# A change to a kernel

A Trainium2 kernel in Tile for eight cores. Each change is traced through the code before it is run; then its result is given, and at the end why.

## The inputs

From the reference program:

~~~python
D_MODEL = 1024
BATCH = 1
SEQ = 1024
DEPTH = 1
N_HEADS = 8
N_KV_HEADS = 2
HEAD_DIM = 64
Q_WIDTH = N_HEADS * HEAD_DIM
KV_WIDTH = N_KV_HEADS * HEAD_DIM
ROPE_THETA = 500000.0
ROT_FRACTION = 4
IDX_HEADS = 8
IDX_DIM = 64
IDXQ_WIDTH = IDX_HEADS * IDX_DIM
TOPK_MAX = 256
Q_BLOCK = 128
CONV_DIM = 512
CONV_WIDTH = 3
N_BRANCHES = 2
IN_SPLIT_SIZES = (Q_WIDTH, KV_WIDTH, KV_WIDTH, IDXQ_WIDTH, IDX_DIM, IDX_HEADS,
                  CONV_DIM, CONV_DIM, CONV_DIM, N_BRANCHES * D_MODEL)
IN_WIDTH = Q_WIDTH + 2 * KV_WIDTH + IDXQ_WIDTH + IDX_DIM + IDX_HEADS + 3 * CONV_DIM + N_BRANCHES * D_MODEL
N_GROUPS = 4
EXPERTS_PER_GROUP = 8
N_EXPERTS = N_GROUPS * EXPERTS_PER_GROUP
EXPERT_TOPK = 2
D_EXPERT = 512
EXPERT_BLOCK = 128
LN_EPS = 1e-5
DEEPNORM_ALPHA = (2 * DEPTH) ** 0.25
DEEPNORM_BETA = (8 * DEPTH) ** -0.25
kernel_name = "hybrid_dsa_shortconv_hmoe_block"
_drawn_inputs = setup_float32
def setup_float32(seed: int = 0) -> dict:
    key = jax.random.key(0)
    ks = jax.random.split(key, 20)
    nrm = jax.random.normal
    L = DEPTH
    v_lo = Q_WIDTH + KV_WIDTH
    v_hi = v_lo + KV_WIDTH
    w_in = nrm(ks[1], (L, D_MODEL, IN_WIDTH), jnp.float32) * D_MODEL ** -0.5
    w_in = w_in.at[:, :, v_lo:v_hi].multiply(DEEPNORM_BETA)
    return {
        "x": nrm(ks[0], (BATCH, SEQ, D_MODEL), jnp.float32),
        "w_in": w_in,
        "gate_bias": 0.01 * nrm(ks[2], (L, N_BRANCHES * D_MODEL), jnp.float32),
        "w_attn_up": nrm(ks[3], (L, Q_WIDTH, D_MODEL), jnp.float32) * Q_WIDTH ** -0.5 * DEEPNORM_BETA,
        "w_conv_up": nrm(ks[4], (L, CONV_DIM, D_MODEL), jnp.float32) * CONV_DIM ** -0.5 * DEEPNORM_BETA,
        "conv_w": nrm(ks[5], (L, CONV_WIDTH, CONV_DIM), jnp.float32) * CONV_WIDTH ** -0.5,
        "w_out": nrm(ks[6], (L, D_MODEL, D_MODEL), jnp.float32) * D_MODEL ** -0.5 * DEEPNORM_BETA,
        "ln1_g": 1.0 + 0.02 * nrm(ks[7], (L, D_MODEL), jnp.float32),
        "ln1_b": 0.02 * nrm(ks[8], (L, D_MODEL), jnp.float32),
        "router_group_w": nrm(ks[9], (L, D_MODEL, N_GROUPS), jnp.float32) * D_MODEL ** -0.5,
        "router_group_b": 0.01 * nrm(ks[10], (L, N_GROUPS), jnp.float32),
        "router_expert_w": nrm(ks[11], (L, N_GROUPS, D_MODEL, EXPERTS_PER_GROUP), jnp.float32) * D_MODEL ** -0.5,
        "router_expert_b": 0.01 * nrm(ks[12], (L, N_GROUPS, EXPERTS_PER_GROUP), jnp.float32),
        "w_gate_e": nrm(ks[13], (L, N_EXPERTS, D_MODEL, D_EXPERT), jnp.float32) * D_MODEL ** -0.5,
        "w_up_e": nrm(ks[14], (L, N_EXPERTS, D_MODEL, D_EXPERT), jnp.float32) * D_MODEL ** -0.5,
        "w_down_e": nrm(ks[15], (L, N_EXPERTS, D_EXPERT, D_MODEL), jnp.float32) * D_EXPERT ** -0.5 * DEEPNORM_BETA,
        "ln2_g": 1.0 + 0.02 * nrm(ks[16], (L, D_MODEL), jnp.float32),
        "ln2_b": 0.02 * nrm(ks[17], (L, D_MODEL), jnp.float32),
    }
def setup_float32(seed=0):
    import zlib
    import numpy as np
    out = dict(_drawn_inputs(seed))
    spreads = {}
    factors = {'gate_bias': 41.528,
     'w_attn_up': 3.267,
     'router_group_b': 8.0,
     'router_expert_b': 21.19,
     'ln2_g': 8.152,
     'ln2_b': 8.206}
    for name, (base, spread) in spreads.items():
        noise = np.random.default_rng([zlib.crc32(name.encode()), seed]).standard_normal(out[name].shape)
        drawn = base * np.exp(spread * noise) if base else spread * noise
        out[name] = __import__('jax').numpy.asarray(drawn.astype(out[name].dtype))
    for name, factor in factors.items():
        out[name] = (out[name] * factor).astype(out[name].dtype)
    return out
def setup_inputs():
    return {k: jnp.asarray(v).astype(jnp.bfloat16) for k, v in setup_float32(0).items()}
~~~

## The kernel

This version passes the check below. Parts that the changes do not touch are left out, as marked.

~~~python
import numpy as np
import ml_dtypes
import concourse.bass as bass
import concourse.tile as tile
from concourse import mybir
F32 = mybir.dt.float32
BF = mybir.dt.bfloat16
I32 = mybir.dt.int32
ALU = mybir.AluOpType
ACTF = mybir.ActivationFunctionType
AX = mybir.AxisListType
GROUPS = [list(range(8))]
S = 1024
D = 1024
NH = 8
HD = 64
TOPK = 256
NR = 5
HS = 800
BIG = 2.0 ** 100
ALPHA = 2.0 ** 0.25
EPS = 1e-5
def input_shard_spec():
    ax = ("core_a", "core_b", "hbm")
    return {
        "w_gate_e": (None, ax, None, None),
        "w_up_e": (None, ax, None, None),
        "w_down_e": (None, ax, None, None),
    }
def _tables():
    half = 8
    inv = (500000.0 ** (-np.arange(half, dtype=np.float32) / half)).astype(np.float32)
    ang = np.arange(S, dtype=np.float32)[:, None] * inv[None, :]
    cos, sin = np.cos(ang), np.sin(ang)
    row = np.arange(S, dtype=np.float32)[:, None]
    n = row.astype(np.float64) + 1.0
    k = float(TOPK)
# ... lines 38 to 51 left out
def kernel(tc, ins, outs):
# ... lines 53 to 57 left out
    hg_d = nc.dram_tensor("hg_all", [S, D], BF)
    z_d = [nc.dram_tensor(f"z_part{i}", [S + 128, D // 2], BF) for i in range(2)]
    pid = nc.partition_id()
    from contextlib import ExitStack
    with ExitStack() as es:
        P1 = es.enter_context(tc.sbuf_pool(name="p1", bufs=1))
        W = es.enter_context(tc.sbuf_pool(name="wts", bufs=3))
        B8 = es.enter_context(tc.sbuf_pool(name="b8", bufs=2))
        F4 = es.enter_context(tc.sbuf_pool(name="f4", bufs=3))
        B2 = es.enter_context(tc.sbuf_pool(name="b2", bufs=6))
        WK = es.enter_context(tc.sbuf_pool(name="wk", bufs=2))
        PA = es.enter_context(tc.psum_pool(name="pa", bufs=2))
        PB = es.enter_context(tc.psum_pool(name="pb", bufs=4))
        def ps2():
            return PA.tile([128, 1024], F32, name="ps2", tag="ps2")
        def ps1():
            return PB.tile([128, 512], F32, name="ps1", tag="ps1")
        def ps1b():
            return PB.tile([128, 1024], BF, name="ps1b", tag="ps1")
        w_in = ins["w_in"][0].rearrange("(k p) c -> p k c", p=128)
        NQ = 1352
        w1 = W.tile([128, 8, 1536], BF, name="w1", tag="big")
        cst = P1.tile([128, 896], BF, name="cst")
        ident, ones, upper = cst[:, 0:128], cst[:, 128:256], cst[:, 256:384]
        x_own = P1.tile([128, D], BF, name="x_own")
        tab = P1.tile([128, 48], F32, name="tab")
        x_halo = P1.tile([2, D], BF, name="x_halo")
        nc.scalar.dma_start(out=cst[:, 0:128], in_=cst_d[:, 0:128])
        nc.sync.dma_start(out=w1[:, :, 512:768], in_=w_in[:, :, 512:768])
        nc.sync.dma_start(out=x_own[:], in_=ins["x"][0, bass.ds(pid * 128, 128), :])
        nc.sync.dma_start(out=w1[:, :, 1280:NQ], in_=w_in[:, :, 1280:NQ])
        nc.sync.dma_start(out=tab[:], in_=tab_d[bass.ds(pid * 128, 128), :])
        nc.sync.dma_start(out=x_halo[:], in_=ins["x"][0, bass.ds(((pid * 64 + 511) & 511) * 2, 2), :])
        nc.sync.dma_start(out=w1[:, :, 768:1280], in_=w_in[:, :, 768:1280])
        nc.sync.dma_start(out=cst[:, 128:896], in_=cst_d[:, 128:896])
        lnr = P1.tile([4, D], BF, name="lnr")
        for i, n in enumerate(["ln1_g", "ln1_b", "ln2_g", "ln2_b"]):
            nc.scalar.dma_start(out=lnr[i:i + 1, :], in_=ins[n][:, :])
        def after(d, a):
            tc.add_manual_dep(d.ins, a.ins.name, mybir.DependencyInfo(mybir.DependencyClass.Sync, mybir.DependencyReason.DATA), reason="pace")
            return d
        fil = P1.tile([128, 512], BF, name="fil")
        nc.vector.memset(fil[:], 0.0)
        def keep_warm(n, p, ref=None):
            w = p.shape[-1]
            for i in range(n):
                m = nc.tensor.matmul(p, lhsT=fil[:, 0:128], rhs=fil[:, 0:w], start=True, stop=True)
                if i == 0 and ref is not None:
                    after(m, ref)
        keep_warm(10, ps1()[:])
        xT = P1.tile([128, 8, 130], BF, name="xT")
        pt = ps1b()
# ... lines 110 to 112 left out
        def xk(k):
            return xT[:, k, 2:130]
        def proj(ps, segs, ref=None):
            for (o, lo, hi) in segs:
                for k in range(8):
                    mm = nc.tensor.matmul(ps[:, o:o + hi - lo], lhsT=xk(k), rhs=w1[:, k, lo:hi], start=(k == 0), stop=(k == 7))
                    if ref is not None and k == 0:
                        after(mm, ref)
            return mm
        def rope(ps, H, dst):
            v = ps.rearrange("p (h d) -> p h d", d=64)
            a = WK.tile([128, H, 16], F32, name=f"ropea{H}")
            b = WK.tile([128, H, 16], F32, name=f"ropeb{H}")
            nc.vector.tensor_tensor(a[:], v[:, :, 0:16], tab[:, 0:16].unsqueeze(1).to_broadcast([128, H, 16]), op=ALU.mult)
            nc.vector.tensor_tensor(b[:, :, 0:8], v[:, :, 8:16], tab[:, 16:24].unsqueeze(1).to_broadcast([128, H, 8]), op=ALU.mult)
            nc.vector.tensor_tensor(b[:, :, 8:16], v[:, :, 0:8], tab[:, 24:32].unsqueeze(1).to_broadcast([128, H, 8]), op=ALU.mult)
            nc.vector.tensor_tensor(dst[:, :, 0:16], a[:], b[:], op=ALU.add)
            nc.scalar.copy(dst[:, :, 16:64], v[:, :, 16:64])
        p_kv = ps1()
        proj(p_kv, [(0, 512, 640), (128, 1280, 1352), (200, 640, 768)])
        kr = P1.tile([128, 4, 64], BF, name="kr")
        rope(p_kv[:, 0:192], 3, kr[:, 0:3])
        nc.vector.tensor_copy(kr[:, 3], kr[:, 2])
        wi = P1.tile([128, 8], F32, name="wi")
        nc.vector.tensor_copy(wi[:], p_kv[:, 192:200])
        mine = P1.tile([128, 384], BF, name="mine")
        nc.scalar.copy(mine[:, 256:384], p_kv[:, 200:328])
        pk = ps1b()
        krf = kr[:].rearrange("p h d -> p (h d)")
# ... lines 142 to 148 left out
        every = P1.tile([128, 8, 384], BF, name="every")
        with tc.collective(replica_groups=GROUPS, shared_outs=[every[:]], sems=1) as cc:
            inc = cc.remote_dma_broadcast_einops(every[:], mine[:], remote_sem=cc.sems[0], repeat="R p f -> S p R f")
            cc.wait_inc(cc.sems[0], inc, acquire=[every[:]])
        iota_f = F4.tile([128, S], F32, name="iota_f", tag="f4")
        nc.gpsimd.iota(iota_f[:], pattern=[[1, S]], base=0, channel_multiplier=0, allow_small_or_imprecise_dtypes=True)
        iota_b = P1.tile([128, 128], BF, name="iota_b")
        ci = nc.vector.tensor_scalar(iota_b[:], iota_f[:, 0:128], -128.0, None, op0=ALU.add)
        after(ci, mine_i)
        iota_8 = P1.tile([128, 8], F32, name="iota_8")
        nc.gpsimd.iota(iota_8[:], pattern=[[1, 8]], base=0, channel_multiplier=0, allow_small_or_imprecise_dtypes=True)
        pid_i = P1.tile([128, 1], I32, name="part_i")
        nc.gpsimd.iota(pid_i[:], pattern=[[0, 1]], base=0, channel_multiplier=1)
        part_f = P1.tile([128, 1], F32, name="part_f")
        after(nc.vector.tensor_copy(part_f[:], pid_i[:]), mine_i)
        tr = P1.tile([128, 1], F32, name="tr")
        nc.vector.tensor_scalar(tr[:], part_f[:], 1024.0, None, op0=ALU.add)
        val = P1.tile([128, 8, 4, 4], BF, name="val")
        nc.gpsimd.memset(val[:], 1.0)
# ... lines 168 to 170 left out
        mhalf = P1.tile([128, 1], F32, name="mhalf")
        nc.gpsimd.memset(mhalf[:], -0.5)
        phalf = P1.tile([128, 1], F32, name="phalf")
        nc.gpsimd.memset(phalf[:], 0.5)
        cb = B2.tile([128, S], BF, name="cb", tag="b2")
        adm = B2.tile([128, S], BF, name="adm", tag="b2")
        ci = nc.vector.tensor_scalar(adm[:], iota_f[:], tab[:, 32:33], None, op0=ALU.is_le)
        after(ci, mine_i)
        ci = nc.vector.tensor_scalar(cb[:], iota_f[:], tab[:, 32:33], -BIG, op0=ALU.is_gt, op1=ALU.mult)
        after(ci, mine_i)
        def ln_rows(i0):
            lnb = P1.tile([128, 2, D], BF, name="lnb", tag="lnb")
            for i in range(2):
                pl = ps2()
                for hf in range(2):
                    nc.tensor.matmul(pl[:, 512 * hf:512 * hf + 512], lhsT=cst[0:4, i0 + i:i0 + i + 1].to_broadcast([4, 128]),
                                     rhs=lnr[:, 512 * hf:512 * hf + 512], start=True, stop=True)
                nc.scalar.copy(lnb[:, i], pl[:])
            return lnb
        ln1 = ln_rows(0)
        def bulk(o, i, ref=mine_i):
            after(nc.sync.dma_start(out=o, in_=i), ref)
        bulk(w1[:, :, 0:512], w_in[:, :, 0:512])
        rows = P1.tile([128, 128], BF, name="rows")
        nc.gpsimd.memset(rows[:], 0.0)
        bulk(rows[0:16, :], ins["gate_bias"][0].rearrange("(m p) -> m p", p=128))
        bulk(rows[16:28, :], ins["conv_w"][0].rearrange("w (k p) -> (w k) p", p=128))
        w2 = W.tile([128, 8, 1536], BF, name="w2", tag="big")
        for i in range(3):
            bulk(w2[:, :, 512 * i:512 * i + 512], w_in[:, :, 1352 + 512 * i:1864 + 512 * i])
        w3 = W.tile([128, 8, 1536], BF, name="w3", tag="big")
        w3b = W.tile([128, 8, 512], BF, name="w3b", tag="w8", bufs=1)
        wo = W.tile([128, 8, D], BF, name="wo", tag="w16", bufs=1)
# ... lines 204 to 206 left out
        wc = B8.tile([128, 4, D], BF, name="wc", tag="b8")
        bulk(wc[:], ins["w_conv_up"][0].rearrange("(k p) d -> p k d", p=128))
        wa = B8.tile([128, 4, D], BF, name="wa", tag="b8")
        wav = ins["w_attn_up"][0].rearrange("(s j p) d -> s p j d", s=2, j=4)
# ... lines 211 to 215 left out
        rwg = P1.tile([128, 8, 4], BF, name="rwg")
        bulk(rwg[:], ins["router_group_w"][0].rearrange("(p k) g -> p k g", k=8))
        rwe = P1.tile([128, 4, 64], BF, name="rwe")
        bulk(rwe[:], ins["router_expert_w"][0].rearrange("g (p k) e -> p g (k e)", k=8))
        rw = P1.tile([128, 8, 36], BF, name="rw")
# ... lines 221 to 223 left out
        rb = P1.tile([1, 36], BF, name="rb")
# ... lines 225 to 227 left out
        for e in range(4):
            if e < 3:
                t = W.tile([128, 12288], BF, name=f"we{e}", tag="big")
                wgu, wd = t[:, 0:8192], t[:, 8192:12288]
            else:
                wgu = W.tile([128, 8192], BF, name="we3", tag="w16", bufs=1)[:]
                wd = W.tile([128, 4096], BF, name="wd3", tag="w8", bufs=1)[:]
# ... lines 235 to 242 left out
        zt = B2.tile([128, D], BF, name="zt", tag="b2")
        nc.gpsimd.memset(zt[:], 0.0)
        def zero(z, ref):
            for i in range(0, 9, 2):
                n = min(2, 9 - i)
                bulk(z[128 * i:128 * i + 128 * n, :].rearrange("(a p) f -> p a f", p=128), zt[:, 0:512 * n].rearrange("p (a f) -> p a f", a=n), ref=ref)
        zero(z_d[0], mine_i)
        p_qi = ps1()
        proj(p_qi, [(0, 768, 1280)], ref=pk_i)
        qir = P1.tile([128, 8, 64], BF, name="qir")
        rope(p_qi[:], 8, qir[:])
        qiT = P1.tile([128, 8, 128], BF, name="qiT")
# ... lines 255 to 262 left out
        awi = P1.tile([128, 8], F32, name="awi")
        swi = P1.tile([128, 8], F32, name="swi")
        nc.vector.tensor_scalar(swi[:], wi[:], 0.0, 2.0, op0=ALU.is_ge, op1=ALU.mult)
        nc.vector.tensor_scalar(swi[:], swi[:], -1.0, None, op0=ALU.add)
        nc.vector.tensor_tensor(awi[:], wi[:], swi[:], op=ALU.mult)
        dsg = P1.tile([128, 8, 128], BF, name="dsg")
        for h in range(8):
            nc.vector.tensor_scalar(dsg[:, h], ident, swi[:, h:h + 1], None, op0=ALU.mult)
        p_sc = ps2()
        for half in range(2):
            blk = slice(4 * half, 4 * half + 4)
            osl = p_sc[:, 512 * half:512 * half + 512]
            rels = []
            for h in range(8):
                p_r = ps1()
                nc.tensor.matmul(p_r[:], lhsT=qiT[:, h, :], rhs=every[:, blk, 128:256], start=True, stop=True)
                rel = WK.tile([128, 512], BF, name="rel", tag="w1k", bufs=5)
# ... lines 280 to 287 left out
            idx_i = nc.tensor.matmul(osl, lhsT=dsg[:, 7], rhs=rels[7][:], start=False, stop=True)
            hsl = slice(512 * half, 512 * half + 512)
            if half == 0:
                scm = F4.tile([128, S], F32, name="scm", tag="f4")
                s1 = P1.tile([128, 2], F32, name="s1")
                s2 = P1.tile([128, 2], F32, name="s2")
                junk = B2.tile([128, S], BF, name="junk", tag="b2")
                junk2 = B2.tile([128, S], BF, name="junk2", tag="b2")
                sc = F4.tile([128, S], F32, name="sc", tag="f4")
# ... lines 297 to 299 left out
        jobs = []
        p_q = ps1()
        proj(p_q, [(0, 0, 512)], ref=idx_i)
        qf = F4.tile([128, S], F32, name="qf", tag="f4")
# ... lines 304 to 306 left out
        qr2 = P1.tile([128, 4, 2, 64], BF, name="qr2")
        qT = P1.tile([128, 8, 128], BF, name="qT")
        nc.gpsimd.memset(qT[:], 0.0)
        def q_job():
            nc.scalar.copy(qf[:, 0:512], p_q[:])
            nc.gpsimd.tensor_tensor(ra, qv4[:, :, 0:16], tab[:, 0:16].unsqueeze(1).to_broadcast([128, 8, 16]), op=ALU.mult)
            nc.gpsimd.tensor_tensor(rb_[:, :, 0:8], qv4[:, :, 8:16], tab[:, 16:24].unsqueeze(1).to_broadcast([128, 8, 8]), op=ALU.mult)
            nc.gpsimd.tensor_tensor(rb_[:, :, 8:16], qv4[:, :, 0:8], tab[:, 24:32].unsqueeze(1).to_broadcast([128, 8, 8]), op=ALU.mult)
            nc.gpsimd.tensor_tensor(qv4[:, :, 0:16], ra, rb_, op=ALU.add)
            nc.gpsimd.tensor_copy(qr2[:], qv4.rearrange("p (s j) d -> p j s d", s=2))
# ... lines 317 to 319 left out
        cw = P1.tile([128, 12], F32, name="cw")
        nc.scalar.copy(cw[:], ptr[:, 16:28])
        gT = P1.tile([128, 16, 128], BF, name="gT")
        convT = P1.tile([128, 4, 128], BF, name="convT")
        def conv_mm(m):
            pcv = ps1()
            for i, off in enumerate((0, 1024, 512)):
                for k in range(8):
                    nc.tensor.matmul(pcv[:, 130 * i:130 * i + 130], lhsT=w2[:, k, off + 128 * m:off + 128 * m + 128],
                                     rhs=xT[:, k, :], start=(k == 0), stop=(k == 7))
            def job():
                cv = WK.tile([128, 390], BF, name="cv")
                u = WK.tile([128, 130], BF, name="u")
                nc.scalar.copy(cv[:], pcv[:, 0:390])
                nc.gpsimd.tensor_tensor(u[:], cv[:, 0:130], cv[:, 130:260], op=ALU.mult)
                nc.gpsimd.tensor_scalar(u[:, 0:2], u[:, 0:2], tab[:, 33:34], 1.0, op0=ALU.mult, op1=ALU.mult)
                y = WK.tile([128, 3, 128], BF, name="ycv")
                for i in range(3):
                    nc.gpsimd.tensor_scalar(y[:, i], u[:, i:i + 128], cw[:, 4 * i + m:4 * i + m + 1], 1.0, op0=ALU.mult, op1=ALU.mult)
                nc.gpsimd.tensor_tensor(y[:, 0], y[:, 0], y[:, 1], op=ALU.add)
                nc.gpsimd.tensor_tensor(y[:, 0], y[:, 0], y[:, 2], op=ALU.add)
                nc.gpsimd.tensor_tensor(convT[:, m], y[:, 0], cv[:, 262:390], op=ALU.mult)
            jobs.append(job)
        def gate_mm(q4):
            pg = ps1()
            for i in range(4):
                m = 4 * q4 + i
                for k in range(8):
                    wsl = w3[:, k, 128 * m:128 * m + 128] if m < 12 else w3b[:, k, 128 * (m - 12):128 * (m - 12) + 128]
                    nc.tensor.matmul(pg[:, 128 * i:128 * i + 128], lhsT=wsl, rhs=xk(k), start=(k == 0), stop=False)
                nc.tensor.matmul(pg[:, 128 * i:128 * i + 128], lhsT=rows[:], rhs=ident[:, m:m + 1].to_broadcast([128, 128]), start=False, stop=True)
            def job():
                nc.scalar.activation(gT[:, 4 * q4:4 * q4 + 4].rearrange("p a b -> p (a b)"), pg[:], ACTF.Tanh, scale=0.5)
            jobs.append(job)
        def qT_mm():
            pq2 = ps1b()
            for j in range(4):
                nc.tensor.transpose(pq2[:, 128 * j:128 * j + 128], qr2[:, j].rearrange("p s d -> p (s d)"), ident)
            qv = qT[:].rearrange("p (j s) t -> p j s t", s=2)
            pqw = pq2[:, 0:512].rearrange("p (j t) -> p j t", j=4)
            nc.scalar.copy(qv[0:64, :, 0], pqw[0:64])
            nc.scalar.copy(qv[64:128, :, 1], pqw[64:128])
        mean = P1.tile([128, 1], F32, name="mean")
        m2 = P1.tile([128, 1], F32, name="m2")
        ej = P1.tile([128, 2], F32, name="ej")
        ms = P1.tile([128, 1], F32, name="ms")
# ... lines 366 to 368 left out
        var = P1.tile([128, 1], F32, name="var")
        nc.vector.tensor_scalar(var[:], ms[:], m2[:], 1e-30, op0=ALU.subtract, op1=ALU.max)
        std = P1.tile([128, 1], F32, name="std")
        std_i = nc.gpsimd.tensor_tensor(std[:], var[:], phalf[:], op=ALU.pow)
        stp = P1.tile([128, NR + 1], F32, name="stp")
        nc.vector.tensor_scalar(stp[:], tab[:, 36:36 + NR + 1], std[:], None, op0=ALU.mult)
        nst = P1.tile([128, NR + 1], F32, name="nst")
        lo = P1.tile([128, 1], F32, name="lo")
        nc.vector.scalar_tensor_tensor(lo[:], std[:], tab[:, 35:36], mean[:], op0=ALU.mult, op1=ALU.add)
        thr = P1.tile([128, 2], F32, name="thr")
        nc.gpsimd.memset(thr[:, 0:1], float(TOPK) - 0.5)
        nc.gpsimd.memset(thr[:, 1:2], float(2 * TOPK - S) - 0.5)
        cnt = P1.tile([128, 2], F32, name="cnt")
        ee = P1.tile([128, 1], F32, name="ee")
        t1 = P1.tile([128, 1], F32, name="t1")
        t2n = P1.tile([128, 1], F32, name="t2n")
        lop = P1.tile([128, 1], F32, name="lop")
        t2p = P1.tile([128, 1], F32, name="t2p")
        nc.vector.scalar_tensor_tensor(t2n[:], stp[:, 0:1], -2.0, lo[:], op0=ALU.mult, op1=ALU.subtract)
        nc.vector.tensor_tensor(t1[:], lo[:], stp[:, 0:1], op=ALU.add)
        srch = []
        pss, tps = {}, {}
        def att_s(h):
            p_s = ps2()
            for half in range(2):
                osl = p_s[:, 512 * half:512 * half + 512]
                mm = nc.tensor.matmul(osl, lhsT=qT[:, h, :], rhs=every[:, 4 * half:4 * half + 4, 0:128], start=True, stop=True)
                if half == 0 and h >= 2:
                    order("p", mm)
            if h >= 2:
                chain["p"] = mm
            pss[h] = p_s
        def nxt():
            jobs.pop(0)()
# ... lines 403 to 412 left out
        for i in range(NR):
            nc.scalar.activation(junk2[:], sc[:], ACTF.Sign, bias=t2n[:], accum_out=cnt[:, 1:2])
            nc.vector.tensor_scalar(junk[:], sc[:], t1[:], 0.0, op0=ALU.is_ge, op1=ALU.add, accum_out=cnt[:, 0:1])
            if i == 0:
                nc.vector.tensor_scalar(nst[:], stp[:], -1.0, None, op0=ALU.mult)
            else:
                nc.vector.scalar_tensor_tensor(lo[:], ee[:], stp[:, i - 1:i], lo[:], op0=ALU.mult, op1=ALU.add)
            if i < NR - 1:
                nc.vector.scalar_tensor_tensor(t2p[:], stp[:, i + 1:i + 2], -2.0, lo[:], op0=ALU.mult, op1=ALU.subtract)
                nc.vector.tensor_tensor(lop[:], lo[:], stp[:, i + 1:i + 2], op=ALU.add)
            srch.append(nc.vector.scalar_tensor_tensor(ej[:], cnt[:], 0.0, thr[:], op0=ALU.add, op1=ALU.is_ge, accum_out=ee[:]))
# ... lines 424 to 430 left out
        mb = B2.tile([128, S], BF, name="mb", tag="b2")
        nc.vector.tensor_scalar(mb[:], sc[:], lo[:], -4.0 * BIG, op0=ALU.is_lt, op1=ALU.mult)
        nc.scalar.activation(junk2[:], mb[:], ACTF.Identity, scale=0.25 / BIG, accum_out=cnt[:, 1:2])
        neg = F4.tile([128, S], F32, name="neg", tag="f4")
        nc.vector.scalar_tensor_tensor(neg[:], sc[:], -1.0, mb[:], op0=ALU.mult, op1=ALU.add)
        low8 = P1.tile([128, 8], F32, name="low8")
        xtra = P1.tile([128, 1], F32, name="xtra")
        xi = nc.vector.tensor_scalar(xtra[:], cnt[:, 1:2], float(S - TOPK), 7.0, op0=ALU.add, op1=ALU.min)
        after(nc.vector.max(low8[:], neg[:]), xi)
        nc.vector.tensor_scalar(xtra[:], xtra[:], 0.0, None, op0=ALU.max)
        pick = P1.tile([128, 8], F32, name="pick")
        nthr = P1.tile([128, 1], F32, name="nthr")
        nc.vector.scalar_tensor_tensor(pick[:], iota_8[:], xtra[:], low8[:], op0=ALU.is_equal, op1=ALU.mult, accum_out=nthr[:])
        nc.vector.tensor_scalar(nthr[:], nthr[:], -1.0, None, op0=ALU.mult)
        nc.vector.tensor_scalar(mb[:], sc[:], nthr[:], -BIG, op0=ALU.is_lt, op1=ALU.mult)
        while jobs:
            nxt()
        mc = B2.tile([128, 8, 128], BF, name="mc", tag="b2")
        mcf = mc[:].rearrange("p a b -> p (a b)")
        pcs = B2.tile([128, S], BF, name="pcs", tag="b2")
        def merge_conv():
            for hf in range(2):
                pc = ps1()
                for m in range(4):
                    for k in range(4):
                        c0 = 512 * hf + 128 * m
                        nc.tensor.matmul(pc[:, 128 * m:128 * m + 128], lhsT=wc[:, k, c0:c0 + 128], rhs=convT[:, k], start=(k == 0), stop=(k == 3))
                nc.scalar.copy(pcs[:, 512 * hf:512 * hf + 512], pc[:])
            nc.gpsimd.tensor_tensor(mcf, gT[:, 8:16].rearrange("p a b -> p (a b)"), pcs[:], op=ALU.mult)
            nc.gpsimd.tensor_tensor(mcf, mcf, pcs[:], op=ALU.add)
        attn = P1.tile([128, 8, 64], BF, name="attn")
        attnT = P1.tile([128, 4, 128], BF, name="attnT")
        rsm = P1.tile([128, 8], F32, name="rsm")
        p_o = PB.tile([128, 512], F32, name="p_o", tag="ps1")
        pes = {}
        pts = {}
        chain = {}
        def order(eng, ins):
            if eng in chain:
                after(ins, chain[eng])
            chain[eng] = ins
        def att_ml(h):
            p_s = pss[h]
            ml = F4.tile([128, S], F32, name="ml", tag="f4")
            mx = WK.tile([128, 1], F32, name="mx", bufs=3)
            order("v", nc.vector.tensor_tensor_reduce(ml[:], p_s[:], mb[:], -0.125, BIG, op0=ALU.add, op1=ALU.min, accum_out=mx[:]))
            return ml, mx
        def att_exp(h, mlx):
            ml, mx = mlx
            pe = WK.tile([128, S], BF, name="pe", tag="w2k", bufs=7)
            order("a", nc.scalar.activation(pe[:], ml[:], ACTF.Exp, bias=mx[:], scale=-1.0, accum_out=rsm[:, h:h + 1]))
            pes[h] = pe
        def att_t(h):
            ptp = ps1b()
            for r in range(8):
                t = nc.tensor.transpose(ptp[:, 128 * r:128 * r + 128], pes[h][:, 128 * r:128 * r + 128], ident)
                if r == 0:
                    order("p", t)
            chain["p"] = tps[h] = t
            pts[h] = ptp
        def att_pt(h):
            pT = WK.tile([128, S], BF, name="pT", tag="w2k", bufs=7)
            if h in (1, 3, 5):
                order("a", nc.scalar.copy(pT[:], pts[h][:]))
            else:
                order("v", nc.vector.tensor_copy(pT[:], pts[h][:]))
            pts[h] = pT
        def att_pv(h):
            s = h % 2
            for r in range(8):
                m = nc.tensor.matmul(p_o[:, 64 * h:64 * h + 64], lhsT=pts[h][:, 128 * r:128 * r + 128],
                                     rhs=every[:, r, 256 + 64 * s:320 + 64 * s], start=(r == 0), stop=(r == 7))
                if r == 0:
                    order("p", m)
            chain["p"] = m
        pats = {}
        def att_n(j):
            js = slice(2 * j, 2 * j + 2)
            nc.vector.reciprocal(rsm[:, js], rsm[:, js])
            order("v", nc.vector.tensor_tensor(attn[:, js], p_o[:, 128 * j:128 * j + 128].rearrange("p (h d) -> p h d", d=64),
                                    rsm[:, js].unsqueeze(2).to_broadcast([128, 2, 64]), op=ALU.mult))
        def att_n2(j):
            js = slice(2 * j, 2 * j + 2)
            pat = ps1b()
            order("p", nc.tensor.transpose(pat[:, 0:128], attn[:, js].rearrange("p h d -> p (h d)"), ident))
            order("v", nc.vector.tensor_copy(attnT[:, j], pat[:, 0:128]))
        for h in range(8):
            mlx = att_ml(h)
            if h >= 1:
                att_t(h - 1)
            if h + 2 < 8:
                att_s(h + 2)
            if h >= 2 and h - 2 in (1, 3, 5):
                att_pt(h - 2)
            att_exp(h, mlx)
            if h >= 2 and h - 2 not in (1, 3, 5):
                att_pt(h - 2)
            if h >= 3:
                att_pv(h - 3)
            if h == 4:
                att_n(0)
            if h == 5:
                att_n2(0)
                merge_conv()
            if h == 6:
                att_n(1)
            if h == 7:
                att_n2(1)
        pa = [ps2(), ps2()]
        def att_c(j):
            for m in range(8):
                psl = pa[m // 4][:, 0:512]
                if j == 0 and m % 4 == 0:
                    nc.tensor.matmul(psl, lhsT=fil[:, 0:128], rhs=fil[:], start=True, stop=False)
                nc.tensor.matmul(psl[:, 128 * (m % 4):128 * (m % 4) + 128], lhsT=wa[:, j, 128 * m:128 * m + 128], rhs=attnT[:, j], start=False, stop=False)
                if j == 3 and m % 4 == 3:
                    nc.tensor.matmul(psl, lhsT=fil[:, 0:128], rhs=fil[:], start=False, stop=True)
        att_pv(5)
        att_n(2)
        att_t(7)
        att_c(0)
        att_pt(6)
        att_pv(6)
        att_pt(7)
        att_n2(2)
        att_c(1)
        att_pv(7)
        att_n(3)
        att_c(2)
        att_n2(3)
        p_m = [ps1(), ps1()]
        keep_warm(1, p_m[0][:])
        att_c(3)
        st1 = P1.tile([128, 2, 6], F32, name="st1")
        for hf in range(2):
            for i in range(2):
                nc.tensor.matmul(p_m[hf][:], lhsT=cst[:, 384 + 128 * i:512 + 128 * i], rhs=x_own[:, 512 * hf:512 * hf + 512], start=(i == 0), stop=False)
        mT = B2.tile([128, 8, 128], BF, name="mT", tag="b2")
        for hf in range(2):
            t = WK.tile([128, 512], BF, name="mtmp", tag="w1k", bufs=5)
            ti = nc.vector.scalar_tensor_tensor(t[:], gT[:, 4 * hf:4 * hf + 4].rearrange("p a b -> p (a b)"), 1.0, pa[hf][:, 0:512], op0=ALU.add, op1=ALU.mult)
            if hf == 1:
                after(ti, mi)
            mi = nc.vector.tensor_tensor(mT[:, 4 * hf:4 * hf + 4].rearrange("p a b -> p (a b)"), t[:],
                                    mc[:, 4 * hf:4 * hf + 4].rearrange("p a b -> p (a b)"), op=ALU.add)
        for hf, k in [(hf, 4 * q + k) for q in range(2) for hf in range(2) for k in range(4)]:
            nc.tensor.matmul(p_m[hf][:], lhsT=mT[:, k], rhs=wo[:, k, 512 * hf:512 * hf + 512], start=False, stop=(k == 7))
            if k == 7:
                nc.vector.bn_stats(st1[:, hf], p_m[hf][:])
        def layer_norm(st, y, eps, lnb, dst_bf):
            mv = WK.tile([128, 2], F32, name="mv")
            ag = nc.vector.bn_aggr(mv[:], st[:].rearrange("p a b -> p (a b)"))
            rs = WK.tile([128, 1], F32, name="rs")
            nc.vector.tensor_scalar(rs[:], mv[:, 1:2], eps, None, op0=ALU.add)
            nc.gpsimd.tensor_tensor(rs[:], rs[:], mhalf[:], op=ALU.pow)
            nb = WK.tile([128, 1], F32, name="nb")
            nc.vector.scalar_tensor_tensor(nb[:], mv[:, 0:1], -1.0, rs[:], op0=ALU.mult, op1=ALU.mult)
            n = WK.tile([128, D], BF, name="lnn", tag="w2k", bufs=7)
            h0, h1 = slice(0, 512), slice(512, 1024)
            nc.scalar.activation(n[:, h1], y[1][:], ACTF.Identity, bias=nb[:], scale=rs[:])
            nc.vector.tensor_scalar(n[:, h0], y[0][:], rs[:], nb[:], op0=ALU.mult, op1=ALU.add)
            for c in (h0, h1):
                nc.vector.tensor_tensor(n[:, c], n[:, c], lnb[:, 0, c], op=ALU.mult)
                nc.vector.tensor_tensor(dst_bf[:, c], n[:, c], lnb[:, 1, c], op=ALU.add)
            return ag
        hb = B2.tile([128, D], BF, name="hb", tag="b2")
        ag1 = layer_norm(st1, p_m, 4.0 * EPS, ln1, hb[:])
        p_r = ps1()
        keep_warm(12, p_r[:], ag1)
        es2 = ExitStack()
        gall = P1.tile([128, 8, 32], BF, name="gall")
        cc = es2.enter_context(tc.collective(replica_groups=GROUPS, shared_outs=[hg_d[:, :], gall[:]], sems=3))
        i0 = cc.remote_dma_broadcast_einops(hg_d[:, 0:HS], hb[:, 0:HS], remote_sem=cc.sems[0], repeat="R p f -> S (R p) f")
        hT = B2.tile([128, 8, 128], BF, name="hT", tag="b2")
        pth2 = ps1b()
        for k in range(8):
            nc.tensor.transpose(pth2[:, 128 * k:128 * k + 128], hb[:, k::8], ident)
        nc.vector.tensor_copy(hT[:].rearrange("p k t -> p (k t)"), pth2[:])
        nc.tensor.matmul(p_r[:, 0:36], lhsT=ones[0:1, :], rhs=rb[:], start=True, stop=False)
        for k in range(8):
            nc.tensor.matmul(p_r[:, 0:36], lhsT=hT[:, k], rhs=rw[:, k], start=False, stop=(k == 7))
        ngm = P1.tile([128, 1], F32, name="ngm")
        nc.vector.tensor_reduce(ngm[:], p_r[:, 0:4], axis=AX.X, op=ALU.max, negate=True)
        ge = P1.tile([128, 4], F32, name="ge")
        gs = P1.tile([128, 1], F32, name="gs")
        ge_i = nc.scalar.activation(ge[:], p_r[:, 0:4], ACTF.Exp, bias=ngm[:], accum_out=gs[:])
        gob = P1.tile([128, 4], F32, name="gob")
        nc.vector.tensor_scalar(gob[:], p_r[:, 0:4], ngm[:], BIG, op0=ALU.add, op1=ALU.mult)
        em = P1.tile([128, 32], F32, name="em")
        nc.vector.tensor_tensor(em[:].rearrange("p (g e) -> p g e", g=4), p_r[:, 4:36].rearrange("p (g e) -> p g e", g=4),
                                gob[:].unsqueeze(2).to_broadcast([128, 4, 8]), op=ALU.add)
        t8 = P1.tile([128, 8], F32, name="t8")
        nc.vector.max(t8[:], em[:])
        nm1 = P1.tile([128, 1], F32, name="nm1")
        nc.vector.tensor_scalar(nm1[:], t8[:, 0:1], -1.0, None, op0=ALU.mult)
        ex = P1.tile([128, 32], F32, name="ex")
        nc.scalar.activation(ex[:], em[:], ACTF.Exp, bias=nm1[:])
        gx = P1.tile([128, 32], F32, name="gx")
        es_ = P1.tile([128, 1], F32, name="es")
# ... lines 630 to 632 left out
        gw = P1.tile([128, 32], BF, name="gw")
        nc.vector.tensor_scalar(gw[:], gx[:], es_[:], None, op0=ALU.mult)
        i1 = cc.remote_dma_broadcast_einops(gall[:], gw[:], remote_sem=cc.sems[1], repeat="R p f -> S p R f")
        i2 = cc.remote_dma_broadcast_einops(hg_d[:, HS:D], hb[:, HS:D], remote_sem=cc.sems[2], repeat="R p f -> S (R p) f")
        cc.wait_inc(cc.sems[1], i1, acquire=[gall[:]])
        cc.wait_inc(cc.sems[0], i0, acquire=[hg_d[:, 0:HS]])
        cc.wait_inc(cc.sems[2], i2, acquire=[hg_d[:, HS:D]])
        es2.close()
        p_p = ps1()
        keep_warm(9, p_p[:], ge_i)
        own = gall[:, :, bass.ds(pid * 4, 4)]
        msk = P1.tile([128, 8, 4], BF, name="msk")
        nc.vector.tensor_scalar(msk[:], own, 0.0, None, op0=ALU.is_gt)
        nc.vector.tensor_copy(val[:, :, :, 2], own)
        mf = msk[:].rearrange("p b e -> p (b e)")
        nc.tensor.matmul(p_p[:, 0:32], lhsT=upper, rhs=mf, start=True, stop=False)
        for sft in range(1, 8):
            nc.tensor.matmul(p_p[:, 4 * sft:32], lhsT=ones, rhs=mf[:, 0:32 - 4 * sft], start=False, stop=(sft == 7))
        p_i = ps1()
        keep_warm(4, p_i[:])
        posf = P1.tile([128, 4, 8, 2], BF, name="posf")
        for i in range(2):
            nc.vector.scalar_tensor_tensor(posf[:, :, :, i].rearrange("p e b -> p b e"), msk[:], -128.0, p_p[:, 0:32].rearrange("p (b e) -> p b e", b=8), op0=ALU.mult, op1=ALU.add)
        oh = B8.tile([128, 4, 8, 128], BF, name="oh", tag="b8")
        gidx = P1.tile([128, 4], I32, name="gidx")
        sidx = P1.tile([128, 4], I32, name="sidx")
        gate = P1.tile([128, 4], F32, name="gate")
        emp = P1.tile([128, 4], F32, name="emp")
        xes = []
        for e in range(4):
# ... lines 663 to 666 left out
            keep_warm((2, 1, 1, 2)[e], p_i[:, 64:512])
            c = slice(e, e + 1)
            with nc.allow_low_precision("integer token ids"):
                nc.vector.tensor_reduce(gidx[:, c], p_i[:, 4 * e:4 * e + 2], axis=AX.X, op=ALU.add)
            xe = WK.tile([128, D], BF, name="xe", tag="w2k", bufs=7)
            gi = nc.gpsimd.indirect_dma_start(out=xe[:], out_offset=None, in_=hg_d[:, :],
                                              in_offset=bass.IndirectOffsetOnAxis(ap=gidx[:, c], axis=0))
            xes.append(xe)
        bulk(we[2][0], ins["w_gate_e"][0, 2].rearrange("(k p) f -> p k f", p=128), ref=gi)
        bulk(we[2][1], ins["w_up_e"][0, 2].rearrange("(k p) f -> p k f", p=128), ref=gi)
        bulk(we[2][2], ins["w_down_e"][0, 2].rearrange("(k p) f -> p k f", p=128), ref=gi)
        zero(z_d[1], gi)
        ln2 = ln_rows(2)
        piv = p_i[:, 0:16].rearrange("p (e c) -> p e c", c=4)
        nc.vector.tensor_scalar(emp[:], piv[:, :, 3], -1.0, 1.0, op0=ALU.mult, op1=ALU.add)
        nc.vector.scalar_tensor_tensor(sidx[:], emp[:], tr[:], gidx[:], op0=ALU.mult, op1=ALU.add)
        nc.vector.tensor_scalar(gate[:], piv[:, :, 2], 0.5, None, op0=ALU.mult)
        xts, hids = {}, {}
        def ex_t(e):
            pxt = ps1b()
            for k in range(8):
                nc.tensor.transpose(pxt[:, 128 * k:128 * k + 128], xes[e][:, 128 * k:128 * k + 128], ident)
            xeT = WK.tile([128, 8, 128], BF, name="xeT", tag="w2k", bufs=7)
            nc.vector.tensor_copy(xeT[:].rearrange("p k t -> p (k t)"), pxt[:])
            xts[e] = xeT
        def ex_gu(e):
# ... lines 693 to 704 left out
            tg = WK.tile([128, 512], BF, name="tg", tag="w1k", bufs=5)
            nc.scalar.activation(tg[:], pg, ACTF.Tanh, scale=0.5)
            nc.vector.scalar_tensor_tensor(tg[:], tg[:], 1.0, pg, op0=ALU.add, op1=ALU.mult)
            hid = WK.tile([128, 4, 128], BF, name="hid", tag="w1k", bufs=5)
# ... lines 709 to 711 left out
        def ex_d(e):
            wd = we[e][2]
            hid = hids[e]
            p_y = [ps1(), ps1()]
            for hf in range(2):
                for m in range(4):
                    nc.tensor.matmul(p_y[hf][:], lhsT=hid[:, m], rhs=wd[:, m, 512 * hf:512 * hf + 512], start=(m == 0), stop=(m == 3))
            for hf in range(2):
                c = slice(512 * hf, 512 * hf + 512)
                ye = WK.tile([128, 512], BF, name="ye", tag="w1k", bufs=5)
                if hf == 0:
                    nc.scalar.activation(ye[:], p_y[0][:], ACTF.Copy, scale=gate[:, e:e + 1])
                else:
                    nc.vector.tensor_scalar(ye[:], p_y[1][:], gate[:, e:e + 1], None, op0=ALU.mult)
                sc_i = nc.gpsimd.indirect_dma_start(out=z_d[hf][:, :], out_offset=bass.IndirectOffsetOnAxis(ap=sidx[:, e:e + 1], axis=0),
                                                    in_=ye[:], in_offset=None, compute_op=ALU.add)
            return sc_i
        def load3(i, ref):
            n = ("w_gate_e", "w_up_e", "w_down_e")[i]
            bulk(we[3][i], ins[n][0, 3].rearrange("(k p) f -> p k f", p=128), ref=ref)
        for i in range(3):
            load3(i, gi)
# ... lines 734 to 742 left out
        rcv = W.tile([128, 2, 8, 512], BF, name="rcv", tag="big")
        with tc.collective(replica_groups=GROUPS, shared_outs=[rcv[:]], sems=2) as cc:
            inc = [cc.remote_dma_broadcast_einops(rcv[:, hf], z_d[hf][0:S, :], remote_sem=cc.sems[hf], rearrange="R (S p) f -> S p R f") for hf in range(2)]
            for hf in range(2):
                cc.wait_inc(cc.sems[hf], inc[hf], acquire=[rcv[:, hf]])
        p_f = [ps1(), ps1()]
        keep_warm(22, p_f[0][:])
        st2 = P1.tile([128, 2, 6], F32, name="st2")
        for hf in range(2):
            osl = p_f[hf][:]
            for i in range(2):
                nc.tensor.matmul(osl, lhsT=cst[:, 640 + 128 * i:768 + 128 * i], rhs=hb[:, 512 * hf:512 * hf + 512], start=(i == 0), stop=False)
            for r in range(8):
                nc.tensor.matmul(osl, lhsT=ident, rhs=rcv[:, hf, r], start=False, stop=(r == 7))
            nc.vector.bn_stats(st2[:, hf], osl)
        ob = B2.tile([128, D], BF, name="ob", tag="b2")
        layer_norm(st2, p_f, EPS, ln2, ob[:])
        oall = W.tile([128, 8, D], BF, name="oall", tag="big")
        with tc.collective(replica_groups=GROUPS, shared_outs=[oall[:]], sems=1) as cc:
            inc = cc.remote_dma_broadcast_einops(oall[:], ob[:], remote_sem=cc.sems[0], repeat="R p f -> S p R f")
            cc.wait_inc(cc.sems[0], inc, acquire=[oall[:]])
        nc.sync.dma_start(out=out[0].rearrange("(r p) d -> p r d", p=128), in_=oall[:])
~~~

## The check

Each version is built for the chip and then run in the instruction-level simulator with its race detector on. The run must end, and the outputs must be finite and agree with the reference within bounds. A version can fail by a data race, a semaphore race, a deadlock, NaN or inf, wrong values, a read of memory that it has not written, or a refusal by the build. The simulator fills memory that was never written with NaN and refuses most reads of bytes that still belong to an earlier tile. Tile gives a tile its slot at its first write; tiles of one tag take their slots in the order in which the code first writes them, while other ready work may be reordered; a deadlock over slots is found when the kernel is built.

## Change 1, to the kernel above

~~~diff
--- before.py
+++ after.py
@@ -2,6 +2,7 @@
 import ml_dtypes
 import concourse.bass as bass
 import concourse.tile as tile
+from concourse import libnrt
 from concourse import mybir
 F32 = mybir.dt.float32
 BF = mybir.dt.bfloat16
@@ -448,27 +449,31 @@
         mc = B2.tile([128, 8, 128], BF, name="mc", tag="b2")
         mcf = mc[:].rearrange("p a b -> p (a b)")
         pcs = B2.tile([128, S], BF, name="pcs", tag="b2")
-        def merge_conv():
-            for hf in range(2):
-                pc = ps1()
-                for m in range(4):
-                    for k in range(4):
-                        c0 = 512 * hf + 128 * m
-                        nc.tensor.matmul(pc[:, 128 * m:128 * m + 128], lhsT=wc[:, k, c0:c0 + 128], rhs=convT[:, k], start=(k == 0), stop=(k == 3))
-                nc.scalar.copy(pcs[:, 512 * hf:512 * hf + 512], pc[:])
-            nc.gpsimd.tensor_tensor(mcf, gT[:, 8:16].rearrange("p a b -> p (a b)"), pcs[:], op=ALU.mult)
-            nc.gpsimd.tensor_tensor(mcf, mcf, pcs[:], op=ALU.add)
+        chain = {}
+        def order(eng, ins):
+            if eng in chain:
+                after(ins, chain[eng])
+            chain[eng] = ins
+        g1 = gT[:, 8:16].rearrange("p a b -> p (a b)")
+        nc.gpsimd.tensor_scalar(g1, g1, 1.0, None, op0=ALU.add)
+        def merge_conv(hf):
+            pc = ps1()
+            c = slice(512 * hf, 512 * hf + 512)
+            for m in range(4):
+                for k in range(4):
+                    c0 = 512 * hf + 128 * m
+                    mm = nc.tensor.matmul(pc[:, 128 * m:128 * m + 128], lhsT=wc[:, k, c0:c0 + 128], rhs=convT[:, k], start=(k == 0), stop=(k == 3))
+                    if m + k == 0:
+                        order("p", mm)
+            chain["p"] = mm
+            order("a", nc.scalar.copy(pcs[:, c], pc[:]))
+            nc.gpsimd.tensor_tensor(mcf[:, c], g1[:, c], pcs[:, c], op=ALU.mult)
         attn = P1.tile([128, 8, 64], BF, name="attn")
         attnT = P1.tile([128, 4, 128], BF, name="attnT")
         rsm = P1.tile([128, 8], F32, name="rsm")
         p_o = PB.tile([128, 512], F32, name="p_o", tag="ps1")
         pes = {}
         pts = {}
-        chain = {}
-        def order(eng, ins):
-            if eng in chain:
-                after(ins, chain[eng])
-            chain[eng] = ins
         def att_ml(h):
             p_s = pss[h]
             ml = F4.tile([128, S], F32, name="ml", tag="f4")
@@ -527,15 +532,13 @@
                 att_pt(h - 2)
             if h >= 3:
                 att_pv(h - 3)
-            if h == 4:
+            if h == 5:
                 att_n(0)
-            if h == 5:
+            if h == 6:
                 att_n2(0)
-                merge_conv()
-            if h == 6:
+                merge_conv(0)
+            if h == 7:
                 att_n(1)
-            if h == 7:
-                att_n2(1)
         pa = [ps2(), ps2()]
         def att_c(j):
             for m in range(8):
@@ -546,12 +549,14 @@
                 if j == 3 and m % 4 == 3:
                     nc.tensor.matmul(psl, lhsT=fil[:, 0:128], rhs=fil[:], start=False, stop=True)
         att_pv(5)
+        att_n2(1)
+        att_pt(6)
         att_n(2)
+        merge_conv(1)
         att_t(7)
-        att_c(0)
-        att_pt(6)
         att_pv(6)
         att_pt(7)
+        att_c(0)
         att_n2(2)
         att_c(1)
         att_pv(7)
@@ -583,15 +588,15 @@
             rs = WK.tile([128, 1], F32, name="rs")
             nc.vector.tensor_scalar(rs[:], mv[:, 1:2], eps, None, op0=ALU.add)
             nc.gpsimd.tensor_tensor(rs[:], rs[:], mhalf[:], op=ALU.pow)
+            n = WK.tile([128, D], BF, name="lnn", tag="w2k", bufs=7)
             nb = WK.tile([128, 1], F32, name="nb")
-            nc.vector.scalar_tensor_tensor(nb[:], mv[:, 0:1], -1.0, rs[:], op0=ALU.mult, op1=ALU.mult)
-            n = WK.tile([128, D], BF, name="lnn", tag="w2k", bufs=7)
             h0, h1 = slice(0, 512), slice(512, 1024)
+            d0 = nc.vector.scalar_tensor_tensor(n[:, h0], y[0][:], mv[:, 0:1], lnb[:, 0, h0], op0=ALU.subtract, op1=ALU.mult)
+            after(nc.vector.scalar_tensor_tensor(nb[:], mv[:, 0:1], -1.0, rs[:], op0=ALU.mult, op1=ALU.mult), d0)
             nc.scalar.activation(n[:, h1], y[1][:], ACTF.Identity, bias=nb[:], scale=rs[:])
-            nc.vector.tensor_scalar(n[:, h0], y[0][:], rs[:], nb[:], op0=ALU.mult, op1=ALU.add)
-            for c in (h0, h1):
-                nc.vector.tensor_tensor(n[:, c], n[:, c], lnb[:, 0, c], op=ALU.mult)
-                nc.vector.tensor_tensor(dst_bf[:, c], n[:, c], lnb[:, 1, c], op=ALU.add)
+            nc.vector.scalar_tensor_tensor(dst_bf[:, h0], n[:, h0], rs[:], lnb[:, 1, h0], op0=ALU.mult, op1=ALU.add)
+            nc.vector.tensor_tensor(n[:, h1], n[:, h1], lnb[:, 0, h1], op=ALU.mult)
+            nc.vector.tensor_tensor(dst_bf[:, h1], n[:, h1], lnb[:, 1, h1], op=ALU.add)
             return ag
         hb = B2.tile([128, D], BF, name="hb", tag="b2")
         ag1 = layer_norm(st1, p_m, 4.0 * EPS, ln1, hb[:])
@@ -758,7 +763,19 @@
         ob = B2.tile([128, D], BF, name="ob", tag="b2")
         layer_norm(st2, p_f, EPS, ln2, ob[:])
         oall = W.tile([128, 8, D], BF, name="oall", tag="big")
-        with tc.collective(replica_groups=GROUPS, shared_outs=[oall[:]], sems=1) as cc:
-            inc = cc.remote_dma_broadcast_einops(oall[:], ob[:], remote_sem=cc.sems[0], repeat="R p f -> S p R f")
-            cc.wait_inc(cc.sems[0], inc, acquire=[oall[:]])
-        nc.sync.dma_start(out=out[0].rearrange("(r p) d -> p r d", p=128), in_=oall[:])
+        ov = out[0].rearrange("(r p) d -> p r d", p=128)
+        with tc.collective(replica_groups=GROUPS, shared_outs=[oall[:]], sems=2) as cc:
+            for arm in tc.SwitchCoreId(engines=[mybir.EngineType.Pool], n=128):
+                rank = arm.logical % 8
+                phys = [libnrt.logical_to_physical_core_id(arm.logical - rank + r, arm.node_id_4) for r in range(8)]
+                dst = libnrt.PhysicalAddress.from_phys(phys[0], node_id=arm.node_id_4)
+                mask = [libnrt.get_dma_mask_from_physical(p, phys[0]) for p in phys]
+                for hf in range(2):
+                    c = slice(512 * hf, 512 * hf + 512)
+                    cc.remote_dma(oall[:, rank, c], ob[:, c], remote_sem=cc.sems[hf], pid=dst.pnc, routing_id=dst.rid, dma_engine_mask=mask[rank])
+                if rank == 0:
+                    for hf in range(2):
+                        cc.wait_inc(cc.sems[hf], sum(bin(m).count("1") for m in mask), acquire=[oall[:, :, 512 * hf:512 * hf + 512]])
+        for hf in range(2):
+            c = slice(512 * hf, 512 * hf + 512)
+            nc.sync.dma_start(out=ov[:, :, c], in_=oall[:, :, c])
~~~

### Trace

1. The diff, in order:
   - Import: `libnrt` is added.
   - `order` and `chain` move above `merge_conv`. `g1` is gT[:, 8:16], raised in place by 1.0.
   - `merge_conv(hf)` handles one half: one ps1 bank, 512 columns of pcs and mc (tag b2).
   - Attention loop: att_n(0) moves to h=5, att_n2(0) and merge_conv(0) to h=6, att_n(1) to h=7.
   - Tail: att_n2(1), att_pt(6), att_n(2), merge_conv(1), att_t(7), att_pv(6), att_pt(7), att_c(0).
   - layer_norm: the h0 half becomes two fused Vector instructions, and n is declared earlier (tag w2k).
   - Final exchange: a switch on the core id, `cc.remote_dma` to phys[0], two semaphores, a wait only in rank 0's arm, and two output DMAs.

2. Is the merge algebra kept? Before: g*pcs, then plus pcs. Now `nc.gpsimd.tensor_scalar(g1, g1, 1.0, None, op0=ALU.add)` followed by g1*pcs, the same value up to one bf16 rounding. The writers of gT[:, 8:16] are the gate jobs with q4 = 2 and 3. `while jobs: nxt()` is traced before the new line, so Tile orders the add after them. The later gT read in mT uses 4*hf to 4*hf+4, blocks 0 to 7, which are untouched. All GpSimd operands are SBUF (gT, pcs, mc), as its lack of a PSUM port requires.

3. Does each mc column get written before mT reads it? merge_conv(0) writes 0:512 at h=6, and merge_conv(1) writes 512:1024 after att_n(2). mT for hf=0 reads mc blocks 0:4, for hf=1 blocks 4:8. Both calls precede that read in the trace, so Tile supplies the dependency.

4. Can the four ps1 slots lock? p_o takes one at att_pv(0), h=3.
   - h=5: att_t(4), att_pt(3), att_pv(2), att_n(0) reading heads 0 and 1, whose att_pv(0) and att_pv(1) came at h=3 and h=4.
   - h=6: ptp5 is new, att_pt(4) frees ptp4, then pat0 and pc0. Held: p_o, ptp5, pat0, pc0, exactly four, with pat0 and pc0 released by copies traced at once.
   - h=7: ptp6 takes pat0's or an older released slot, and att_pt(5) frees ptp5.
   - Tail: pat1 is copied, att_pt(6) frees ptp6, pc1 is copied by ScalarE, then ptp7 is written.
   
   Every release needed is traced before the tile that needs it.

5. Do the chains make a cycle? On "p" the tail order is pv(5), pat1 transpose, first merge matmul, ptp7, pv(6). On "v" it is att_n(1), pat1 copy, pT6 copy, att_n(2). On "a" pcs follows exp(7). Each `after` points from a later traced instruction to an earlier one, so no loop closes. att_s uses `order` as a closure, and moving the definition earlier leaves it bound.

6. Are att_n reads right? att_n(1) at h=7 needs heads 2 and 3: att_pv(2) at h=5, att_pv(3) at h=6. att_n(2) needs heads 4 and 5: att_pv(4) at h=7, att_pv(5) just before. att_pv(6) follows in the trace. Each head starts its group in bank p_o only after the former group has ended, so the whole-bank bit clear that the Trainium skill's "PSUM — Partial Sum Buffer" gives for a first matmul harms no open group. Its data stay. att_c(0) reads attnT[:, 0], written at h=6; att_c(1) reads attnT[:, 1], from att_n2(1).

7. Does w2k, with seven slots, hold? At h=7 the live tiles are at most pe6, pT4, pT5 and pe7; in the tail pe7, pT5, pT6 and pT7. The lnn tile keeps its place in the tag's first-write order. This closes with room.

8. Layer norm: h0 now is ((y − mean)·g)·rs + b, equal to the former expression. d0 has one PSUM tensor, y[0], with lnb in SBUF and a pointer scalar, which meets the one-PSUM-input limit. `after(..., d0)` orders nb behind d0, and ScalarE reads nb afterwards. No wait points back to nb.

9. Final exchange, senders. Core `rank` issues `cc.remote_dma(oall[:, rank, c], ob[:, c], ...)` with `pid=dst.pnc`, and dst comes from phys[0] for every rank. First trip, rank 0: destination rank 0, block 0. Middle, rank 3: destination rank 0, block 3. Last, rank 7: destination rank 0, block 7. Rank 0 thus receives eight blocks in each half. No line sends anything into the oall of ranks 1 to 7.

10. Semaphore count on rank 0: half 0 uses sems[0], half 1 uses sems[1]. The wait value is the sum of set bits over all eight masks, needing every sender's full share if each masked engine adds one. How `remote_dma` counts is not visible in the printed lines. The halves do not share a semaphore, so an increment of one cannot fill the other's wait.

11. What do ranks 1 to 7 read? The last two lines stand outside the arms and outside any rank test: `nc.sync.dma_start(out=ov[:, :, c], in_=oall[:, :, c])`. Formerly every core received a full oall by `remote_dma_broadcast_einops` and waited for it. Now `if rank == 0` guards the wait, and step 9 shows that no writer exists elsewhere. Do they read clean bytes? The tag big has three slots, filled in order w1, w2, w3, we0, we1, we2, rcv, oall. By rotation oall lies on the slot of w2 and we1, so on ranks 1 to 7 its bytes are an expert's weights left from that tile.

12. Does some line close this? `shared_outs=[oall[:]]` declares the region and gives Tile a dependency, but moves no bytes. `acquire` occurs only in rank 0's arm. ob is never copied into oall locally either. Thus seven cores copy 2 KiB × 8 per partition that nobody wrote for this tile. Whether the check inspects only rank 0's output is not printed. If the read were let through, those cores' outputs would hold weights instead of the result.

13. Weighing: the attention reorder, the merge and the norm close. The remaining fault is the unguarded output read of oall on ranks 1 to 7. It occurs on every schedule and is met at the read, before any comparison of values. The forecast is a read of bytes still belonging to an earlier tile. The main doubt is whether declaring the shared output counts as ownership and whether only rank 0's output is compared.

Verdict before the run: it reads memory that it has not written, or goes out of bounds (chance of passing: 42 in 100).

### Result

The version read memory that it had not written, or went out of bounds.

~~~text
concourse.bass_interp.WorkerFailure: Worker process crashed during simulation: 2 (exit code 1), 3 (exit code 1), 4 (exit code 1), 5 (exit code 1), 6 (exit code 1), 7 (exit code 1), 8 (exit code 1)
Worker 2 raised RuntimeError: Attempt to read data for sbuf tensor oall_1892 (id: 216) accessed memory that's potentially conflicting with
- we1_305 (line 231, id: 44)
(The other workers' errors are in this exception's `raised`, and on stderr.)
~~~

## Trying a fix

Step 11 found this fault. In the message, workers 2 to 8 are ranks 1 to 7, oall_1892 (id 216) is the unwritten tile, and we1_305 (line 231, id 44) is the slot's former tile. Every rank must receive both halves, because each one copies out.

~~~diff
--- before.py
+++ after.py
@@ -763,19 +763,11 @@
         ob = B2.tile([128, D], BF, name="ob", tag="b2")
         layer_norm(st2, p_f, EPS, ln2, ob[:])
-        oall = W.tile([128, 8, D], BF, name="oall", tag="big")
+        oall = W.tile([128, 2, 8, 512], BF, name="oall", tag="big")
         ov = out[0].rearrange("(r p) d -> p r d", p=128)
         with tc.collective(replica_groups=GROUPS, shared_outs=[oall[:]], sems=2) as cc:
-            for arm in tc.SwitchCoreId(engines=[mybir.EngineType.Pool], n=128):
-                rank = arm.logical % 8
-                phys = [libnrt.logical_to_physical_core_id(arm.logical - rank + r, arm.node_id_4) for r in range(8)]
-                dst = libnrt.PhysicalAddress.from_phys(phys[0], node_id=arm.node_id_4)
-                mask = [libnrt.get_dma_mask_from_physical(p, phys[0]) for p in phys]
-                for hf in range(2):
-                    c = slice(512 * hf, 512 * hf + 512)
-                    cc.remote_dma(oall[:, rank, c], ob[:, c], remote_sem=cc.sems[hf], pid=dst.pnc, routing_id=dst.rid, dma_engine_mask=mask[rank])
-                if rank == 0:
-                    for hf in range(2):
-                        cc.wait_inc(cc.sems[hf], sum(bin(m).count("1") for m in mask), acquire=[oall[:, :, 512 * hf:512 * hf + 512]])
+            inc = [cc.remote_dma_broadcast_einops(oall[:, hf], ob[:, 512 * hf:512 * hf + 512], remote_sem=cc.sems[hf], repeat="R p f -> S p R f") for hf in range(2)]
+            for hf in range(2):
+                cc.wait_inc(cc.sems[hf], inc[hf], acquire=[oall[:, hf]])
         for hf in range(2):
             c = slice(512 * hf, 512 * hf + 512)
-            nc.sync.dma_start(out=ov[:, :, c], in_=oall[:, :, c])
+            nc.sync.dma_start(out=ov[:, :, c], in_=oall[:, hf])
~~~

Each core now receives eight blocks per half and its two output copies wait for them, 16 increments on each of two semaphores. The tile keeps its 16 KiB per partition, and the slot count is unchanged. The form follows the rcv exchange and the old repeat= push. The remaining doubt is a fault in the reordered attention, merge or norm that the crash hid, above all wrong values; steps 2 to 8 speak against one. Chance of passing: 87 in 100.

The patched version passed the check.

The run confirms that reads of `oall` are clean once every core receives both halves; the patched version was not run on a chip. It cures the fault but gives up the gather to `phys[0]` by `cc.remote_dma`, and `libnrt` stays imported unused. The halves, two semaphores and the attention, merge and norm edits remain. Confining the output copies to rank 0 would also remove these reads; whether the check would accept it depends on which cores' outputs it compares. The new tile shape was not tested alone.

## Why change 1 failed

The deciding rule, no read of bytes still belonging to an earlier tile, is the check's. Before the change, the broadcast wrote every core's `oall` before its output copy. Padding the other arms' count at the join delivers no bytes. On a chip, ranks 1 to 7 would copy stale bytes to their `out`; whether anyone uses those copies, or whether `out` is shared, is not printed.

The trace in hindsight. The forecast was right, by the real cause. Steps 9 and 11 decided it, and both hold.

Step 13 left open whether `shared_outs` makes the bytes readable. The failure settles that it does not. Whether only rank 0's output is compared stays open: the failure came at a read, and the patched version fills `out` from a complete `oall` on all eight cores. Step 10's question of how `remote_dma` counts also stays open, since the patched version no longer calls it. The pass agrees with steps 2 to 8, whose edits it keeps.

To carry over. When a broadcast to all cores becomes a gather to one, check that every core that later reads its destination tile still has the bytes it reads written there, or confine those reads to the receiving core. A count padded at the join of the arms does not mean that data arrived on the others.
